# A change to a kernel

A Trainium2 kernel in raw Bass for eight cores. Each change is traced through the code before it is run; then its result is given, and at the end why.

## The inputs

From the reference program:

~~~python
D_MODEL = 1024
BATCH = 8
SEQ = 2048
DEPTH = 1
MEM_LEN = 256
ROPE_THETA = 500000.0
EPS = 1e-6
NEG = -1e30
Q_BLOCK = 128
N_BRANCH = 3
BRANCH_WIDTH = 512
A_HEADS = 8
A_HEAD_DIM = 64
A_ROT = A_HEAD_DIM // 4
IDX_HEADS = 8
IDX_DIM = 64
TOPK_MAX = 256
B_HEADS = 8
B_NOPE = 64
B_ROPE = 32
B_VDIM = 64
B_QK = B_NOPE + B_ROPE
B_Q_RANK = 384
B_KV_RANK = 256
M_HEADS = 4
M_HEAD_DIM = 128
SPLITS = (
    A_HEADS * A_HEAD_DIM,
    A_HEADS * A_HEAD_DIM,
    A_HEADS * A_HEAD_DIM,
    IDX_HEADS * IDX_DIM,
    IDX_DIM,
    IDX_HEADS,
    BRANCH_WIDTH,
    B_Q_RANK,
    B_KV_RANK,
    B_ROPE,
    BRANCH_WIDTH,
    M_HEADS * M_HEAD_DIM,
    BRANCH_WIDTH,
    N_BRANCH * D_MODEL,
)
D_IN = (4 * A_HEADS * A_HEAD_DIM + IDX_DIM + IDX_HEADS + BRANCH_WIDTH
        + B_Q_RANK + B_KV_RANK + B_ROPE + BRANCH_WIDTH
        + M_HEADS * M_HEAD_DIM + BRANCH_WIDTH + N_BRANCH * D_MODEL)
def setup_inputs(seed: int = 0) -> dict:
    key = jax.random.key(seed)
    ks = jax.random.split(key, 24)
    f32 = jnp.float32
    def w(k, shape, fan_in):
        return jax.random.normal(k, shape, f32) * (fan_in ** -0.5)
    def gain(k, shape):
        return 1.0 + 0.02 * jax.random.normal(k, shape, f32)
    x = jax.random.normal(ks[0], (BATCH, SEQ, D_MODEL), f32)
    mem = jax.random.normal(ks[1], (BATCH, MEM_LEN, D_MODEL), f32)
    offsets = jax.random.randint(ks[2], (BATCH, 1), 0, 4096, dtype=jnp.int32)
    positions = offsets + jnp.arange(SEQ, dtype=jnp.int32)[None, :]
    return {
        "x": x,
        "mem": mem,
        "positions": positions,
        "g_norm": gain(ks[3], (DEPTH, D_MODEL)),
        "w_in": w(ks[4], (DEPTH, D_MODEL, D_IN), D_MODEL),
        "g_qn_a": gain(ks[5], (DEPTH, A_HEAD_DIM)),
        "g_kn_a": gain(ks[6], (DEPTH, A_HEAD_DIM)),
        "g_cq": gain(ks[7], (DEPTH, B_Q_RANK)),
        "g_ckv": gain(ks[8], (DEPTH, B_KV_RANK)),
        "w_uq": w(ks[9], (DEPTH, B_Q_RANK, B_HEADS * B_QK), B_Q_RANK),
        "w_ukv": w(ks[10], (DEPTH, B_KV_RANK, B_HEADS * (B_NOPE + B_VDIM)), B_KV_RANK),
        "g_qn_b": gain(ks[11], (DEPTH, B_QK)),
        "g_kn_b": gain(ks[12], (DEPTH, B_QK)),
        "g_mem": gain(ks[13], (DEPTH, D_MODEL)),
        "w_mem_kv": w(ks[14], (DEPTH, D_MODEL, 2 * M_HEADS * M_HEAD_DIM), D_MODEL),
        "g_qn_m": gain(ks[15], (DEPTH, M_HEAD_DIM)),
        "g_kn_m": gain(ks[16], (DEPTH, M_HEAD_DIM)),
        "w_branch": w(ks[17], (DEPTH, N_BRANCH, BRANCH_WIDTH, D_MODEL), BRANCH_WIDTH),
        "w_out": w(ks[18], (DEPTH, D_MODEL, D_MODEL), D_MODEL),
    }
~~~

## The kernel

This version passes the check below. Parts that the changes do not touch are left out, as marked.

~~~python
from contextlib import ExitStack
import numpy as np
import concourse.bass as bass
import concourse.mybir as mybir
from concourse.alu_op_type import AluOpType as ALU
from concourse.bass_utils import run_bass_kernel_spmd
F32 = mybir.dt.float32
BF16 = mybir.dt.bfloat16
I32 = mybir.dt.int32
AF = mybir.ActivationFunctionType
AX = mybir.AxisListType
S = 2048
D = 1024
NT = 16
# ... lines 15 to 24 left out
def build_program():
# ... lines 26 to 41 left out
    pe, act, dve, pool, sp = nc.tensor, nc.scalar, nc.vector, nc.gpsimd, nc.sync
    with ExitStack() as es:
        uniq = [0]
        def sbt(stack, name, shape, dt):
            uniq[0] += 1
            return stack.enter_context(nc.sbuf_tensor("sb%d_%s" % (uniq[0], name), list(shape), dt))
        def ring(stack, name, shape, dt, n):
            return [sbt(stack, name, shape, dt) for _ in range(n)]
        def sig(name):
            return Sig(nc, es, name)
        pairs = [es.enter_context(nc.psum_tensor("bank%d" % k, [128, 2, 512], F32)) for k in range(4)]
# ... lines 53 to 60 left out
        def weave(parts):
            left = [[lo, k, gen, lo, hi] for k, (gen, lo, hi) in enumerate(parts)]
            while left:
                part = min(left, key=lambda p: (p[0], p[1]))
# ... lines 65 to 69 left out
        def run(*stages):
            for name in ("sp", "pool", "pe", "act", "dve"):
                weave([(gens[name], lo, hi) for gens, leave, lo, hi in stages if name in gens])
            for gens, leave, lo, hi in stages:
                leave()
            barrier()
        gk = sbt(es, "gk", [128, 27], F32)
        gh = sbt(es, "gh", [128, 96], F32)
        identb = sbt(es, "identb", [128, 128], BF16)
# ... lines 79 to 94 left out
        pl = sig("pool_own")
        def pl_inc(inst):
            inst.then_inc(pl.s, 1)
            pl.b += 1
            return pl.b
        def ac_inc(inst):
            inst.then_inc(ac.s, 1)
            ac.b += 1
            return ac.b
# ... lines 104 to 109 stand in the diff
                    sp.dma_start(out=t[:], in_=d_[:, :]).then_inc(const_ld[k].s, 16)
                yield 0.01
            def dve_const():
                dve.wait_ge(const_ld[0].s, 16)
                dve.tensor_copy(out=identb[:], in_=cstf[:, 0:128]).then_inc(ident_ready.s, 1)
                dve.memset(epst[:], EPS).then_inc(ident_ready.s, 1)
                yield 0.05
                dve.tensor_scalar(out=cbig[:], in0=cstf[:, 128:256], scalar1=BIG, scalar2=None, op0=ALU.mult)
                dve.tensor_copy(out=tri01[:], in_=cstf[:, 280:408])
# ... lines 119 to 121 left out
                n = dv_inc(dve.tensor_copy(out=posf[:], in_=posi[:]))
                yield 0.1
                dve.wait_ge(dv.s, n)
                n = dv_inc(dve.tensor_tensor(out=u_t[:], in0=posf[:].unsqueeze(2).to_broadcast([128, NT, 24]),
                                             in1=invf.unsqueeze(1).to_broadcast([128, NT, 24]), op=ALU.mult))
                for k, shift in enumerate((0.0, 0.25)):
# ... lines 128 to 134 left out
                    n = dv_inc(dve.tensor_copy(out=ki_t[:], in_=vk))
                    yield at + 0.1
                    dve.wait_ge(dv.s, n)
                    n = dv_inc(dve.tensor_copy(out=kf_t[:], in_=ki_t[:]))
                    yield at + 0.15
                    dve.wait_ge(dv.s, n)
                    n = dv_inc(dve.tensor_tensor(out=vk, in0=vk, in1=kf_t[:], op=ALU.subtract))
                    yield at + 0.2
                    dve.wait_ge(dv.s, n)
                    n = dv_inc(dve.tensor_scalar(out=m1_t[:], in0=vk, scalar1=0.5, scalar2=None, op0=ALU.is_gt))
                    yield at + 0.25
                    dve.wait_ge(dv.s, n)
                    n = dv_inc(dve.tensor_tensor(out=vk, in0=vk, in1=m1_t[:], op=ALU.subtract))
                    yield at + 0.3
                    dve.wait_ge(dv.s, n)
                    n = dv_inc(dve.tensor_scalar(out=m1_t[:], in0=vk, scalar1=-0.5, scalar2=None, op0=ALU.is_lt))
                    yield at + 0.35
                    dve.wait_ge(dv.s, n)
# ... lines 153 to 166 stand in the diff
        wb = ring(es, "wb", [128, 8, 512], BF16, 2)
        stg_ld = [sig("stg_ld0"), sig("stg_ld1")]
        stg_free = [sig("stg_free0"), sig("stg_free1")]
        w_ready = [sig("w_ready0"), sig("w_ready1")]
        w_free = [sig("w_free0"), sig("w_free1")]
        W = {"ki": (win_d, C_KI, 72, GK_NORM, 0), "qi": (win_d, C_QI, 512, GK_NORM, 1), "va": (win_d, C_VA, 512, GK_NORM, 0),
             "za": (win_d, C_ZA, 512, GK_NORM, 1), "ka": (win_d, C_KA, 512, GK_NORM, 0), "qa": (win_d, C_QA, 512, GK_NORM, 1),
# ... lines 174 to 177 left out
        for n_ in W:
            W_USE[n_] = sum(1 for m_ in W_USE if W[m_][4] == W[n_][4]) + 1
# ... lines 180 to 182 left out
        def load_stage(names, blocks=()):
            todo = []
            for name in names:
                src, c0, ncols, gain, k = W[name]
                for s0 in range(0, ncols, 128):
                    n = min(128, ncols - s0)
                    todo.append((src[0:1024, c0 + s0:c0 + s0 + n], 8, n, wb[k][:, 0:8, s0:s0 + n], gain,
                                 w_ready[k] if s0 + n == ncols else None, (w_free[k], W_USE[name] - 1) if s0 == 0 and W_USE[name] > 1 else None))
            todo += list(blocks)
            use_of = []
            for _ in todo:
                k = chunk_no[0] % 2
                chunk_no[0] += 1
                stg_loads[k] += 1
                use_of.append((k, stg_uses[k], stg_loads[k]))
                stg_uses[k] += 1
            def sp_load():
                for m, (src_ap, kch, n, dst_ap, gain, ready, after) in enumerate(todo):
                    k, use, loads = use_of[m]
                    if use > 0:
                        sp.wait_ge(stg_free[k].s, use)
                    sp.dma_start(out=stg[k][:, 0:kch, 0:n], in_=src_ap.rearrange("(kc p) n -> p kc n", p=128)).then_inc(stg_ld[k].s, 16)
                    yield (m + 1) / len(todo)
            def pool_load():
                for m, (src_ap, kch, n, dst_ap, gain, ready, after) in enumerate(todo):
                    k, use, loads = use_of[m]
                    if after is not None:
                        pool.wait_ge(after[0].s, after[1])
                    pool.wait_ge(stg_ld[k].s, 16 * loads)
                    if gain is None:
                        pool.tensor_copy(out=dst_ap, in_=stg[k][:, 0:kch, 0:n]).then_inc(stg_free[k].s, 1)
                    else:
                        pool.tensor_tensor(out=dst_ap, in0=stg[k][:, 0:kch, 0:n], in1=gain[:, 0:kch].unsqueeze(2).to_broadcast([128, kch, n]),
                                           op=ALU.mult).then_inc(stg_free[k].s, 1)
                    if ready is not None:
                        pool.wait_ge(stg_free[k].s, use + 1)
                        pool.sem_inc(ready.s, 1)
                    yield (m + 1) / len(todo)
            return {"sp": sp_load(), "pool": pool_load()}, lambda: None
        def pe_weight(name):
            k = W[name][4]
            pe.wait_ge(w_ready[k].s, W_USE[name])
            return wb[k]
        def pe_weight_done(name):
            pe.drain().then_inc(w_free[W[name][4]].s, 1)
        def pe_mm(ps_ap, lhs_of, rhs_of, kch):
            for kc in range(kch):
                inst = pe.matmul(ps_ap, lhsT=lhs_of(kc), rhs=rhs_of(kc), start=(kc == 0), stop=(kc == kch - 1))
# ... lines 231 to 257 stand in the diff
                    u = t - 3
                    if u >= 0:
# ... lines 260 to 290 stand in the diff
                    yield (t + 1) / (N + 3)
            def dve_rows():
                for t in range(N + 3):
                    v = t - 2
                    if 0 <= v < N:
# ... lines 296 to 304 stand in the diff
                    yield (t + 1) / (N + 3)
            return {"sp": sp_rows(), "pe": pe_rows(), "act": act_rows(), "dve": dve_rows()}, lambda: None
        tb_own = sig("tb_own")
        def pool_tables(Ct, St, f0, half, gain):
            cosv = COS[:, :, f0:f0 + half]
            sinv = SIN[:, :, f0:f0 + half]
            C4 = Ct[:].rearrange("p i (a d) -> p i a d", a=2)
            if gain is None:
                pool.tensor_copy(out=C4, in_=cosv.unsqueeze(2).to_broadcast([128, NT, 2, half]))
                pool.tensor_copy(out=St[:, :, half:2 * half], in_=sinv)
                inst = pool.tensor_scalar(out=St[:, :, 0:half], in0=sinv, scalar1=-1.0, scalar2=None, op0=ALU.mult)
                inst.then_inc(tb_own.s, 1)
                tb_own.b += 1
                return
            g1 = gain[:, 0:half].unsqueeze(1).to_broadcast([128, NT, half])
            g2 = gain[:, half:2 * half].unsqueeze(1).to_broadcast([128, NT, half])
            pool.tensor_tensor(out=C4[:, :, 0, :], in0=cosv, in1=g1, op=ALU.mult)
            pool.tensor_tensor(out=C4[:, :, 1, :], in0=cosv, in1=g2, op=ALU.mult)
            pool.tensor_tensor(out=St[:, :, half:2 * half], in0=sinv, in1=g1, op=ALU.mult)
            pool.tensor_tensor(out=St[:, :, 0:half], in0=sinv, in1=g2, op=ALU.mult).then_inc(tb_own.s, 1)
            tb_own.b += 1
            pool.wait_ge(tb_own.s, tb_own.b)
            pool.tensor_scalar(out=St[:, :, 0:half], in0=St[:, :, 0:half], scalar1=-1.0, scalar2=None, op0=ALU.mult).then_inc(tb_own.s, 1)
            tb_own.b += 1
        def tables_stage(items):
            def pool_make():
                for k, it in enumerate(items):
                    pool_tables(*it)
                    yield (k + 1) / len(items)
            return {"pool": pool_make()}, lambda: None
        kx_x = sig("kx_x")
        kx_bf = sig("kx_bf")
# ... lines 337 to 385 stand in the diff
                    n = dv_inc(dve.tensor_tensor(out=m2[t % 2][:, :, 8:16], in0=X[:, :, 0:8], in1=SI[:, i0:i0 + 2, 8:16], op=ALU.mult))
# ... lines 387 to 398 stand in the diff
        lh_rs = sig("lh_rs")
        lh_raw = sig("lh_raw")
        lh_free = sig("lh_free")
        lh_rot = sig("lh_rot")
        lh_tr = sig("lh_tr")
        lh_out = sig("lh_out")
        def heads_stage(st, name, X, srcT, N, H, d, rot, factor, dstT, gcol):
            hb = ring(st, "lhhb", [128, 2, 512], BF16, 2)
            sq = ring(st, "lhsq", [128, 2 * H, d], F32, 2) if factor is None else None
            ss = ring(st, "lhss", [128, 2 * H], F32, 2) if factor is None else None
            rs = ring(st, "lhrs", [128, 2 * H], F32, 2) if factor is None else None
            rw = rot[2] if rot is not None else 0
            rf = ring(st, "lhrf", [128, 2 * H, rw], F32, 2) if rot is not None else None
            m1 = ring(st, "lhm1", [128, 2 * H, rw], F32, 2) if rot is not None else None
            m2 = ring(st, "lhm2", [128, 2 * H, rw], F32, 2) if rot is not None else None
# ... lines 414 to 416 left out
            nx = len(X)
            def heads(ap):
                return ap.rearrange("p a (h d) -> p (a h) d", h=H)
# ... lines 420 to 444 left out
            def act_heads():
                for t in range(L):
                    if t < N and factor is None:
# ... lines 448 to 450 left out
                        act.activation(out=sq[t % 2][:], in_=heads(X[t % nx][:]), func=AF.Square).then_inc(lh_sq.s, 1)
                    u = t - 2
                    if 0 <= u < N:
                        act.wait_ge(lh_tr.s, lo[lh_tr] + u + 1)
                        src = pairs[2][:].rearrange("p a (b t) -> p (a b) t", b=2)
                        dst = dstT[:, 0:4, u * 256:(u + 1) * 256]
                        if gcol is None:
                            act.activation(out=dst, in_=src, func=AF.Copy).then_inc(lh_out.s, 1)
                        else:
                            act.activation(out=dst, in_=src, func=AF.Identity, scale=gcol).then_inc(lh_out.s, 1)
                    if t < N and factor is None:
# ... lines 462 to 466 left out
                        act.activation(out=rs[t % 2][:], in_=rs[t % 2][:], func=AF.Exp, scale=-0.5).then_inc(lh_rs.s, 1)
                    yield (t + 1) / L
            def dve_heads():
                for t in range(L):
                    v = t - 1
                    if 0 <= v < N:
# ... lines 473 to 481 left out
                        if rot is not None:
                            if v >= 2:
                                dve.wait_ge(lh_rot.s, lo[lh_rot] + v - 1)
                            dve.tensor_tensor(out=rf[v % 2][:], in0=x3[:, :, 0:rw], in1=f.unsqueeze(2).to_broadcast([128, 2 * H, rw]), op=ALU.mult).then_inc(lh_raw.s, 1)
                        dve.tensor_tensor(out=heads(hb[v % 2][:])[:, :, rw:d], in0=x3[:, :, rw:d], in1=f.unsqueeze(2).to_broadcast([128, 2 * H, d - rw]), op=ALU.mult).then_inc(lh_free.s, 1)
                    if t < N and factor is None:
                        dve.wait_ge(lh_sq.s, lo[lh_sq] + t + 1)
                        dve.tensor_reduce(out=ss[t % 2][:], in_=sq[t % 2][:], axis=AX.X, op=ALU.add).then_inc(lh_ss.s, 1)
                    yield (t + 1) / L
            def pool_heads():
                C, S_, _ = rot
                half = rw // 2
                pool.wait_ge(tb_own.s, tb_own.b)
                for t in range(L):
                    v = t - 1
                    if 0 <= v < N:
# ... lines 498 to 500 left out
                        S1 = S_[:, 2 * v:2 * v + 2, 0:half].unsqueeze(2).to_broadcast([128, 2, H, half])
                        S2 = S_[:, 2 * v:2 * v + 2, half:rw].unsqueeze(2).to_broadcast([128, 2, H, half])
# ... lines 503 to 507 left out
                        pool.wait_ge(pl.s, n)
                        pool.tensor_tensor(out=heads(hb[v % 2][:])[:, :, 0:rw], in0=m1[v % 2][:], in1=m2[v % 2][:], op=ALU.add).then_inc(lh_rot.s, 1)
# ... lines 510 to 528 left out
        def plain_stage(items):
# ... lines 530 to 533 left out
            def pe_plain():
                for n, (it, u, first, last) in enumerate(units):
# ... lines 536 to 539 left out
                    if it[0] == "silu":
                        b, t = u // 4, u % 4
                        pe_mm(pairs[3][:, n % 2, :], lambda kc: w[:, kc, b * 128:(b + 1) * 128], lambda kc: hT[:, kc, t * 512:(t + 1) * 512], 8).then_inc(vg_mm.s, 1)
                    else:
                        pe_mm(pairs[3][:, n % 2, :], lambda kc: it[2][:, kc, u * 128:(u + 1) * 128], lambda kc: w[:, kc, 0:512], 8).then_inc(vg_mm.s, 1)
# ... lines 545 to 547 left out
            def act_plain():
                for n, (it, u, first, last) in enumerate(units):
# ... lines 550 to 553 left out
                    else:
                        act.activation(out=it[4](u), in_=pairs[3][:, n % 2, :], func=AF.Copy).then_inc(vg_out.s, 1)
# ... lines 556 to 569 left out
        def attention_stage(st, steps, pe_score_pass, pe_value_pass, span_of, scale, mask_of, yTn):
# ... lines 571 to 574 left out
            N = len(steps)
# ... lines 576 to 586 left out
            def pe_values(n):
                k = block_of[n]
                if masked[n]:
                    pe.wait_ge(at_m.s, b_m + sum(masked[:n + 1]))
# ... lines 591 to 604 left out
            def act_attention():
                for n in range(N + LAG + 1):
                    if n < N:
# ... lines 608 to 611 left out
                        act.activation(out=pT[n % NP][:, :, lo:hi], in_=pairs[n % 2][:, :, lo:hi], func=AF.Exp, scale=float(scale)).then_inc(at_p.s, 1)
                    m = n - LAG - 1
                    if m >= 0 and m == last[block_of[m]]:
# ... lines 615 to 620 left out
                        act.activation(out=rec[k % 2][:], in_=lnd[k % 2][:], func=AF.Exp, scale=-1.0).then_inc(at_r.s, 1)
                    yield (n + 1) / L
            def dve_attention():
                for n in range(N + LAG + 1):
                    if n < N and masked[n]:
                        mask, lo, hi = mask_of(steps[n])
                        dve.wait_ge(at_p.s, b_p + n + 1)
                        dve.tensor_tensor(out=pT[n % NP][:, :, lo:hi], in0=pT[n % NP][:, :, lo:hi],
                                          in1=mask.unsqueeze(1).to_broadcast([128, 2, hi - lo]), op=ALU.mult).then_inc(at_m.s, 1)
# ... lines 630 to 670 left out
                lo, hi = causal_span(step)
                for h in range(2):
                    pe.matmul(po[h * 64:(h + 1) * 64, 0, lo:hi], lhsT=vals[:, j, 2 * b + h, :], rhs=p_[:, h, lo:hi], start=start, stop=stop, skip_group_check=True)
                for h in range(2):
                    inst = pe.matmul(po[h * 64:(h + 1) * 64, 1, lo:hi], lhsT=ones[:, 0:64], rhs=p_[:, h, lo:hi], start=start, stop=stop, skip_group_check=True)
                return inst
            return value_pass
# ... lines 678 to 695 stand in the diff
        es_va = ExitStack()
        qiT = sbt(es_va, "qiT", [128, 4, S], BF16)
        vau = qiT[:].rearrange("p b (i h d) -> p (b i) h d", h=8, d=64)
        es_mask = ExitStack()
        maskT = sbt(es_mask, "maskT", [128, 40 * 512], BF16)
        def mask_at(j, i):
            o_ = mt_off[i // 4] + j * 512 + (i % 4) * 128
            return maskT[:, o_:o_ + 128]
        with ExitStack() as pi:
            kiT = sbt(pi, "kiT", [128, 1, S], BF16)
            bst = sbt(pi, "bst", [128, 14, 4, 6], F32)
            wabs = bst[:].rearrange("p a b c -> p (a b c)")[:, 0:NT * 8].rearrange("p (i h) -> p i h", h=8)
            wsgn = sbt(pi, "wsgn", [128, NT, 8], F32)
            with ExitStack() as pk:
# ... lines 710 to 717 stand in the diff
            AGRP = [(15, 12), (14, 13, 11)]
            ACOL = [(9, 11), (11, 14)]
            VGRP = list(range(2, 11))
            row_off = {i: sum((x + 1) * 128 for x in range(2, i)) for i in TILES}
            irow_all = sbt(pi, "irow", [128, row_off[15] + 2048], F32)
            scr = sbt(pi, "scr", [128, 6784], BF16)
            NR = 4
# ... lines 725 to 728 left out
            mv = sbt(pi, "bmv", [128, 14, 2], F32)
            sd = sbt(pi, "bsd", [128, 14], F32)
            mid = sbt(pi, "bmid", [128, 14], F32)
            low = sbt(pi, "blow", [128, 14], F32)
            stp = sbt(pi, "bstp", [128, 14], F32)
            goal = sbt(pi, "bgoal", [128, 14], F32)
            bctr = sbt(pi, "bctr", [128, 14], F32)
            bwid = sbt(pi, "bwid", [128, 14], F32)
# ... lines 737 to 756 left out
            NS = 4 * NB
# ... lines 758 to 762 left out
            on_act = [(4 * (n + 1)) // 7 > (4 * n) // 7 for n in range(NS)]
            LAGI = 3
            LI = NS + LAGI + 3
            def wait_relu(e, n):
                if on_act[n]:
                    e.wait_ge(ix_ra.s, sum(on_act[:n + 1]))
                else:
                    e.wait_ge(ix_rd.s, n + 1 - sum(on_act[:n + 1]))
# ... lines 771 to 821 left out
            def act_index():
                for n in range(NS + LAGI + 1):
# ... lines 824 to 830 left out
                    if m >= 0 and m % 4 == 3:
# ... lines 832 to 834 left out
                        act.activation(out=row(i)[:, k0:k0 + width(b)], in_=pairs[3][:, b % 2, 0:width(b)], func=AF.Copy).then_inc(ix_row.s, 1)
# ... lines 836 to 861 left out
            def act_deviation():
# ... lines 863 to 866 left out
                act.activation(out=sd[:], in_=sd[:], func=AF.Exp, scale=0.5).then_inc(ix_sd.s, 1)
# ... lines 868 to 876 left out
            def act_search():
                m = 0
                for k in range(NBIS):
                    yield (k + 2) / (NBIS + 3)
                    for g in range(2):
                        if k > 0:
                            act.wait_ge(ix_mid[g].s, k)
                        for i in AGRP[g]:
# ... lines 885 to 887 left out
                            act.activation(out=ja[m % 2][:, 0:(i + 1) * 128], in_=row(i), func=AF.Sign, bias=mid[:, c:c + 1], scale=-1.0, accum_out=cnt[:, c:c + 1]).then_inc(ix_cnt.s, 1)
                            m += 1
            def pool_search():
                n = 0
                for k in range(NBIS):
                    for g in range(2):
# ... lines 894 to 897 left out
                        pool.wait_ge(pl.s, n)
                        n = pl_inc(pool.tensor_scalar(out=hit[:, a:b], in0=hit[:, a:b], scalar1=0.0, scalar2=None, op0=ALU.is_le))
                        pool.wait_ge(pl.s, n)
                        n = pl_inc(pool.tensor_tensor(out=hit[:, a:b], in0=hit[:, a:b], in1=stp[:, a:b], op=ALU.mult))
                        pool.wait_ge(pl.s, n)
                        pool.tensor_tensor(out=mid[:, a:b], in0=hit[:, a:b], in1=low[:, a:b], op=ALU.add).then_inc(ix_mid[g].s, 1)
                        if k < NBIS - 1:
                            n = pl_inc(pool.tensor_scalar(out=stp[:, a:b], in0=stp[:, a:b], scalar1=0.5, scalar2=None, op0=ALU.mult))
                            pool.wait_ge(pl.s, n)
                            n = pl_inc(pool.tensor_scalar(out=hit[:, a:b], in0=stp[:, a:b], scalar1=-0.5 if k < NBIS - 2 else -1.0, scalar2=None, op0=ALU.mult))
                            pool.wait_ge(pl.s, n)
                            pool.wait_ge(ix_mid[g].s, k + 1)
                            n = pl_inc(pool.tensor_tensor(out=low[:, a:b], in0=hit[:, a:b], in1=mid[:, a:b], op=ALU.add))
                            pool.wait_ge(pl.s, n)
# ... lines 912 to 953 left out
            def take_quad(e, n):
# ... lines 955 to 957 left out
                dst = maskT[:, mt_off[i // 4] + j0 * 512:mt_off[i // 4] + (j0 + nb) * 512].rearrange("p (j q) -> p j q", j=nb)[:, :, (i % 4) * 128:(i % 4) * 128 + 128]
                src = banks[n % 4][:, 0:nb * 128].rearrange("p (j q) -> p j q", j=nb)
                e.wait_ge(ix_tr.s, n + 1)
                if e is act:
                    act.activation(out=dst, in_=src, func=AF.Copy).then_inc(ixT_act.s, 1)
                else:
                    dve.tensor_copy(out=dst, in_=src).then_inc(ixT_dve.s, 1)
# ... lines 965 to 1019 left out
        def latent_stage(st, cqT, ckvT, krope):
            sq = ring(st, "cxsq", [128, 384], BF16, 2)
            rb = ring(st, "cxrb", [128, 640], BF16, 2)
            ss = sbt(st, "cxss", [128, 2, NT], F32)
            rs = sbt(st, "cxrs", [128, 2, NT], F32)
            L = NT + 4
            def pe_latent():
                wq = pe_weight("cq")
                wk = pe_weight("ckv")
                for t in range(L):
                    if t < NT:
# ... lines 1031 to 1033 left out
                        pe_mm(pairs[t % 3][:, 1, 0:288], lambda kc: hT[:, kc, t * 128:(t + 1) * 128], lambda kc: wk[:, kc, 0:288], 8).then_inc(cx_x.s, 1)
# ... lines 1035 to 1045 left out
            def act_latent():
                for t in range(L):
                    if t < NT:
                        X = pairs[t % 3]
# ... lines 1050 to 1058 left out
                        act.activation(out=rs[:, :, t], in_=rs[:, :, t], func=AF.Exp, scale=-0.5).then_inc(cx_rs.s, 1)
                    yield (t + 1) / L
            def dve_latent():
                for t in range(L):
                    v = t - 1
                    if 0 <= v < NT:
                        X = pairs[v % 3]
# ... lines 1066 to 1069 left out
                        dve.tensor_scalar(out=rb[v % 2][:, 384:640], in0=X[:, 1, 0:256], scalar1=rs[:, 1, v:v + 1], scalar2=None, op0=ALU.mult).then_inc(cx_bf.s, 1)
# ... lines 1071 to 1091 left out
        def latent_heads_stage(st, srcT, w, kch, keys, dstT, gcol, tab, krg, krss, vals):
            hb = ring(st, "bhhb", [128, 8, 96], BF16, 2)
            sd = 64 if keys else 96
            sq = ring(st, "bhsq", [128, 8, sd], F32, 2)
            ss = ring(st, "bhss", [128, 8], F32, 2)
            rs = ring(st, "bhrs", [128, 8], F32, 2)
            rf = None if keys else ring(st, "bhrf", [128, 8, 32], F32, 2)
            m1 = None if keys else ring(st, "bhm1", [128, 8, 32], F32, 2)
            m2 = None if keys else ring(st, "bhm2", [128, 8, 32], F32, 2)
# ... lines 1101 to 1104 left out
            def evac_on_act(u):
                return (u * n_act) // 16 < ((u + 1) * n_act) // 16
            def pe_latent_heads():
                for t in range(L):
                    if t < NT:
# ... lines 1110 to 1114 left out
                        pe_mm(pairs[t % 2][:, 1, 0:NW], lambda kc: srcT[:, kc, t * 128:(t + 1) * 128], lambda kc: w[:, kc, 512:512 + NW], kch).then_inc(bh_x.s, 1)
# ... lines 1116 to 1130 left out
            def act_latent_heads():
                for t in range(L):
                    if t < NT:
                        X = pairs[t % 2]
# ... lines 1135 to 1139 left out
                        act.activation(out=sq[t % 2][:, :, 0:64], in_=X[:, 0, :].rearrange("p (h d) -> p h d", h=8), func=AF.Square).then_inc(bh_sq.s, 1)
                        if keys:
                            act.activation(out=vals[:, t, :, :], in_=X[:, 1, :].rearrange("p (h d) -> p h d", h=8), func=AF.Copy).then_inc(bh_v.s, 1)
                    u = t - 2
                    if 0 <= u < NT and evac_on_act(u):
                        act.wait_ge(bh_tr.s, lo[bh_tr] + u + 1)
                        act.activation(out=dstT[0:96, :, u * 128:(u + 1) * 128], in_=pairs[2][0:96, :, :].rearrange("p a (b t) -> p (a b) t", t=128), func=AF.Identity,
                                       scale=gcol[0:96, :]).then_inc(bh_outa.s, 1)
                    if t < NT:
# ... lines 1149 to 1155 left out
                        act.activation(out=rs[t % 2][:], in_=rs[t % 2][:], func=AF.Exp, scale=-0.5).then_inc(bh_rs.s, 1)
                    yield (t + 1) / L
            def dve_latent_heads():
                for t in range(L):
                    v = t - 1
                    if 0 <= v < NT:
                        X = pairs[v % 2]
# ... lines 1163 to 1170 left out
                        else:
                            if v >= 2:
                                dve.wait_ge(bh_rot.s, lo[bh_rot] + v - 1)
                            dve.tensor_tensor(out=rf[v % 2][:], in0=X[:, 1, 0:256].rearrange("p (h d) -> p h d", h=8), in1=f.to_broadcast([128, 8, 32]), op=ALU.mult).then_inc(bh_raw.s, 1)
                        dve.tensor_tensor(out=hb[v % 2][:, :, 0:64], in0=X[:, 0, :].rearrange("p (h d) -> p h d", h=8), in1=f.to_broadcast([128, 8, 64]), op=ALU.mult).then_inc(bh_free.s, 1)
# ... lines 1176 to 1184 left out
            def pool_latent_heads():
                C, S_ = tab
# ... lines 1187 to 1224 left out
        def memory_stage(st, hb, sq):
            ss = sbt(st, "mkss", [128, 8], F32)
            rs = sbt(st, "mkrs", [128, 8], F32)
            X = pairs[3]
# ... lines 1229 to 1276 left out
        with ExitStack() as pb:
# ... lines 1278 to 1280 left out
            with ExitStack() as pl_:
# ... lines 1282 to 1286 left out
                pk = ExitStack()
# ... lines 1288 to 1368 left out
        for half in range(2):
# ... lines 1370 to 1391 left out
        with ExitStack() as pf:
# ... lines 1393 to 1432 left out
            def dve_merge():
                own = {}
                for m, (dc, tc, n) in enumerate(units):
# ... lines 1436 to 1440 left out
                    dst = macc[u_ % 2] if n == 0 else tmp[n - 1]
# ... lines 1442 to 1485 left out
def _host_consts():
# ... lines 1487 to 1493 left out
    invf = (np.concatenate([fa, fb]).astype(np.float64) / (2 * np.pi)).astype(np.float32)
    c01t = np.where(q <= k, 1.0, 0.0).astype(np.float32)
    cst = np.concatenate([ident, cb, np.broadcast_to(invf[None, :], (128, 24)), c01t], axis=1)
    return np.ascontiguousarray(cst, dtype=np.float32)
def kernel(x, mem, positions, g_norm, w_in, g_qn_a, g_kn_a, g_cq, g_ckv, w_uq, w_ukv,
# ... lines 1499 to 1507 left out
    def pair_rows(g):
        return np.tile(np.concatenate([one[:16], g[16:64]]), 2)
# ... lines 1510 to 1531 left out
~~~

## The check

Each version is built for the chip and then run in the instruction-level simulator with its race detector on. The run must end, and the outputs must be finite and agree with the reference within bounds. A version can fail by a data race, a semaphore race, a deadlock, NaN or inf, wrong values, a read of memory that it has not written, or a refusal by the build. The simulator fills memory that was never written with NaN and refuses most reads of bytes that still belong to an earlier tile. The race detector takes semaphore waits and drains, with what follows from them, as order. Queue order serves between TensorE's matmuls and transposes, except in the row-tile case below; on another engine it does not order a compute instruction's write after an earlier compute instruction's read, whatever the distance. It also counts as data races, when nothing orders them, two engines on one PSUM bank and 32-partition quadrant, reads included; two matmuls from different row tiles of one tiling mode into one bank and quadrant; and two Pool instructions in which different Q7 cores both read or both write the same 16 partitions, the cores being counted from each operand's start partition. A wait on an engine's compute instruction covers its earlier compute instructions. Most reads of SBUF or PSUM bytes last written under another tensor's name are refused, padding included.

## Change 1, to the kernel above

~~~diff
--- before.py
+++ after.py
@@ -104,6 +104,7 @@
         const_ld = [sig("const_ld%d" % k) for k in range(4)]
         ident_ready = sig("ident_ready")
         turn_ready = sig("turn_ready")
+        trig_ready = sig("trig_ready")
         def const_stage():
             def sp_const():
                 for k, (t, d_) in enumerate(((cstf, cst_d), (gk, gk_d), (posi, pos_d), (gh, gh_d))):
@@ -153,14 +154,15 @@
                     dve.tensor_tensor(out=vk, in0=vk, in1=m1_t[:], op=ALU.add).then_inc(turn_ready.s, 1)
             def act_const():
                 act.wait_ge(ident_ready.s, 2)
-                yield 1.01
+                yield 0.95
                 for k, dst in enumerate((SIN, COS)):
                     act.wait_ge(turn_ready.s, k + 1)
-                    act.activation(out=dst[:], in_=v_t[:, k, :, :], func=AF.Sin, scale=float(2 * np.pi * (1 - 1e-6)))
+                    act.activation(out=dst[:], in_=v_t[:, k, :, :], func=AF.Sin, scale=float(2 * np.pi * (1 - 1e-6))).then_inc(trig_ready.s, 1)
                 act.wait_ge(const_ld[1].s, 16)
                 act.wait_ge(const_ld[3].s, 16)
             def pool_const():
                 pool.wait_ge(const_ld[1].s, 16)
+                pool.wait_ge(trig_ready.s, 2)
                 yield 0.01
             return {"sp": sp_const(), "dve": dve_const(), "act": act_const(), "pool": pool_const()}, lambda: None
         stg = ring(es, "stg", [128, 8, 128], F32, 2)
@@ -231,27 +233,33 @@
             return inst
         hT = sbt(es, "hT", [128, 8, S], BF16)
         memT = sbt(es, "memT", [128, 8, 256], BF16)
-        rx_ld = [sig("rx_ld%d" % k) for k in range(4)]
+        rx_ld = [sig("rx_ld%d" % k) for k in range(6)]
         rx_rs = sig("rx_rs")
         rx_bf = sig("rx_bf")
         rx_tr = sig("rx_tr")
         rx_act = sig("rx_act")
         rx_dve = sig("rx_dve")
+        NX = 6
+        def evac_on_act(u):
+            return u % 3 == 0
+        def wait_hT(e, i):
+            k = sum(evac_on_act(x) for x in range(i + 1))
+            e.wait_ge(rx_act.s, k)
+            if i + 1 > k:
+                e.wait_ge(rx_dve.s, i + 1 - k)
         def rows_stage(st):
-            xin = ring(st, "xin", [128, D], F32, 4)
+            xin = ring(st, "xin", [128, D], F32, NX)
             sq = ring(st, "sq", [128, D], BF16, 2)
             rb = ring(st, "rb", [128, D], BF16, 3)
             ss = sbt(st, "ss", [128, 18], F32)
             rs = sbt(st, "rs", [128, 18], F32)
             N = 18
-            def on_act(t):
-                return t % 4 == 0
             def sp_rows():
                 for t in range(N):
-                    if t >= 4:
-                        sp.wait_ge(rx_bf.s, t - 3)
+                    if t >= NX:
+                        sp.wait_ge(rx_bf.s, t - NX + 1)
                     src = x_d[t * 128:(t + 1) * 128, :] if t < NT else mem_d[(t - NT) * 128:(t - NT + 1) * 128, :]
-                    sp.dma_start(out=xin[t % 4][:], in_=src).then_inc(rx_ld[t % 4].s, 16)
+                    sp.dma_start(out=xin[t % NX][:], in_=src).then_inc(rx_ld[t % NX].s, 16)
                     yield (t + 1) / (N + 3)
             def pe_rows():
                 for t in range(N + 3):
@@ -260,31 +268,28 @@
                         if u == 0:
                             pe.wait_ge(ident_ready.s, 2)
                         pe.wait_ge(rx_bf.s, u + 1)
-                        if u >= 3:
-                            if on_act(u - 3):
-                                pe.wait_ge(rx_act.s, (u - 3) // 4 + 1)
-                            else:
-                                pe.wait_ge(rx_dve.s, u - 2 - ((u - 3) // 4 + 1))
+                        if u >= 2:
+                            wait_hT(pe, u - 2)
                         for b in range(8):
-                            inst = pe.matmul(pairs[u % 3][:, b // 4, (b % 4) * 128:(b % 4 + 1) * 128], lhsT=rb[u % 3][:, b * 128:(b + 1) * 128], rhs=identb[:, :], start=True, stop=True)
+                            inst = pe.matmul(pairs[2 + u % 2][:, b // 4, (b % 4) * 128:(b % 4 + 1) * 128], lhsT=rb[u % 3][:, b * 128:(b + 1) * 128], rhs=identb[:, :], start=True, stop=True)
                         inst.then_inc(rx_tr.s, 1)
                     yield (t + 1) / (N + 3)
             def evac_views(u):
-                src = pairs[u % 3][:].rearrange("p a (b t) -> p (a b) t", t=128)
+                src = pairs[2 + u % 2][:].rearrange("p a (b t) -> p (a b) t", t=128)
                 dst = hT[:, :, u * 128:(u + 1) * 128] if u < NT else memT[:, :, (u - NT) * 128:(u - NT + 1) * 128]
                 return dst, src
             def act_rows():
                 for t in range(N + 3):
                     if t < N:
-                        act.wait_ge(rx_ld[t % 4].s, 16 * (t // 4 + 1))
-                        n = ac_inc(act.activation(out=sq[t % 2][:], in_=xin[t % 4][:], func=AF.Square, accum_out=ss[:, t:t + 1]))
+                        act.wait_ge(rx_ld[t % NX].s, 16 * (t // NX + 1))
+                        n = ac_inc(act.activation(out=sq[t % 2][:], in_=xin[t % NX][:], func=AF.Square, accum_out=ss[:, t:t + 1]))
                         if t % 2 == 1:
                             act.wait_ge(ac.s, n)
                             n = ac_inc(act.activation(out=rs[:, t - 1:t + 1], in_=ss[:, t - 1:t + 1], func=AF.Ln, bias=epst[:], scale=1.0 / D))
                             act.wait_ge(ac.s, n)
                             act.activation(out=rs[:, t - 1:t + 1], in_=rs[:, t - 1:t + 1], func=AF.Exp, scale=-0.5).then_inc(rx_rs.s, 1)
                     u = t - 3
-                    if u >= 0 and on_act(u):
+                    if u >= 0 and evac_on_act(u):
                         act.wait_ge(rx_tr.s, u + 1)
                         dst, src = evac_views(u)
                         act.activation(out=dst, in_=src, func=AF.Copy).then_inc(rx_act.s, 1)
@@ -296,9 +301,9 @@
                         dve.wait_ge(rx_rs.s, v // 2 + 1)
                         if v >= 3:
                             dve.wait_ge(rx_tr.s, v - 2)
-                        dve.tensor_scalar(out=rb[v % 3][:], in0=xin[v % 4][:], scalar1=rs[:, v:v + 1], scalar2=None, op0=ALU.mult).then_inc(rx_bf.s, 1)
+                        dve.tensor_scalar(out=rb[v % 3][:], in0=xin[v % NX][:], scalar1=rs[:, v:v + 1], scalar2=None, op0=ALU.mult).then_inc(rx_bf.s, 1)
                     u = t - 3
-                    if u >= 0 and not on_act(u):
+                    if u >= 0 and not evac_on_act(u):
                         dve.wait_ge(rx_tr.s, u + 1)
                         dst, src = evac_views(u)
                         dve.tensor_copy(out=dst, in_=src).then_inc(rx_dve.s, 1)
@@ -337,49 +342,48 @@
         kx_tr = sig("kx_tr")
         kx_out = sig("kx_out")
         kx_w = sig("kx_w")
+        kx_abs = sig("kx_abs")
         def index_keys_stage(st, CI, SI, kiT, wall, wabs, wsgn):
             hb = ring(st, "kxhb", [128, 2, 2, 64], BF16, 2)
             m1 = ring(st, "kxm1", [128, 2, 16], F32, 2)
             m2 = ring(st, "kxm2", [128, 2, 16], F32, 2)
             N = NT // 2
+            bank = pairs[1][:, 1, :]
+            X = bank[:, 0:144].rearrange("p (a c) -> p a c", a=2)
+            T = bank[:, 256:512]
             def pe_keys():
                 w = pe_weight("ki")
-                for t in range(N + 2):
-                    if t < N:
-                        if t >= 2:
-                            pe.wait_ge(kx_bf.s, t - 1)
-                        for a in range(2):
-                            i = 2 * t + a
-                            inst = pe_mm(pairs[t % 2][:, a, 0:72], lambda kc: hT[:, kc, i * 128:(i + 1) * 128], lambda kc: w[:, kc, 0:72], 8)
-                        inst.then_inc(kx_x.s, 1)
-                    u = t - 1
-                    if 0 <= u < N:
-                        pe.wait_ge(kx_bf.s, u + 1)
-                        if u >= 2:
-                            pe.wait_ge(kx_out.s, u - 1)
-                        for a in range(2):
-                            inst = pe.matmul(pairs[2][:, u % 2, a * 128:(a + 1) * 128], lhsT=hb[u % 2][:, a, :, :].rearrange("p a d -> p (a d)"), rhs=identb[:, :], start=True, stop=True)
-                        inst.then_inc(kx_tr.s, 1)
-                    yield (t + 1) / (N + 2)
+                for t in range(N):
+                    wait_hT(pe, 2 * t + 1)
+                    if t >= 1:
+                        pe.wait_ge(kx_out.s, t)
+                    for a in range(2):
+                        i = 2 * t + a
+                        inst = pe_mm(X[:, a, :], lambda kc: hT[:, kc, i * 128:(i + 1) * 128], lambda kc: w[:, kc, 0:72], 8)
+                    inst.then_inc(kx_x.s, 1)
+                    yield (t + 0.5) / N
+                    pe.wait_ge(kx_bf.s, t + 1)
+                    for a in range(2):
+                        inst = pe.matmul(T[:, a * 128:(a + 1) * 128], lhsT=hb[t % 2][:, a, :, :].rearrange("p a d -> p (a d)"), rhs=identb[:, :], start=True, stop=True)
+                    inst.then_inc(kx_tr.s, 1)
+                    yield (t + 1) / N
                 pe_weight_done("ki")
             def act_keys():
-                for t in range(N + 2):
-                    u = t - 1
-                    if 0 <= u < N:
-                        act.wait_ge(kx_tr.s, u + 1)
-                        act.activation(out=kiT[:, 0, u * 256:(u + 1) * 256], in_=pairs[2][:, u % 2, 0:256], func=AF.Copy).then_inc(kx_out.s, 1)
-                    yield (t + 1) / (N + 2)
-                act.wait_ge(kx_bf.s, N)
-                act.activation(out=wabs, in_=wall, func=AF.Abs, scale=float(64 ** -0.5 * 8 ** -0.5))
+                for t in range(N):
+                    act.wait_ge(kx_w.s, t + 1)
+                    act.activation(out=wabs[:, 2 * t:2 * t + 2, :], in_=wall[:, 2 * t:2 * t + 2, :], func=AF.Abs, scale=float(64 ** -0.5 * 8 ** -0.5)).then_inc(kx_abs.s, 1)
+                    yield (t + 0.5) / N
+                    act.wait_ge(kx_tr.s, t + 1)
+                    act.activation(out=kiT[:, 0, t * 256:(t + 1) * 256], in_=T, func=AF.Copy).then_inc(kx_out.s, 1)
+                    yield (t + 1) / N
             def dve_keys():
                 dve.wait_ge(tb_own.s, tb_own.b)
                 for t in range(N):
-                    X = pairs[t % 2]
                     i0 = 2 * t
                     dve.wait_ge(kx_x.s, t + 1)
                     if t >= 2:
                         dve.wait_ge(kx_tr.s, t - 1)
-                    dve.tensor_copy(out=wall[:, i0:i0 + 2, :], in_=X[:, :, 64:72])
+                    dve.tensor_copy(out=wall[:, i0:i0 + 2, :], in_=X[:, :, 64:72]).then_inc(kx_w.s, 1)
                     dve.tensor_copy(out=hb[t % 2][:, :, :, 16:64], in_=X[:, :, 16:64].unsqueeze(2).to_broadcast([128, 2, 2, 48]))
                     dve.tensor_tensor(out=m1[t % 2][:], in0=X[:, :, 0:16], in1=CI[:, i0:i0 + 2, :], op=ALU.mult)
                     dve.tensor_tensor(out=m2[t % 2][:, :, 0:8], in0=X[:, :, 8:16], in1=SI[:, i0:i0 + 2, 0:8], op=ALU.mult)
@@ -387,12 +391,96 @@
                     dve.wait_ge(dv.s, n)
                     dve.tensor_tensor(out=hb[t % 2][:, :, :, 0:16], in0=m1[t % 2][:].unsqueeze(2).to_broadcast([128, 2, 2, 16]),
                                       in1=m2[t % 2][:].unsqueeze(2).to_broadcast([128, 2, 2, 16]), op=ALU.add).then_inc(kx_bf.s, 1)
-                    yield (t + 1) / (N + 2)
+                    yield (t + 1) / N
                 dve.wait_ge(kx_bf.s, N)
                 n = dv_inc(dve.tensor_scalar(out=wsgn, in0=wall, scalar1=0.0, scalar2=2.0, op0=ALU.is_ge, op1=ALU.mult))
                 dve.wait_ge(dv.s, n)
                 dve.tensor_scalar(out=wsgn, in0=wsgn, scalar1=-1.0, scalar2=None, op0=ALU.add)
             return {"pe": pe_keys(), "act": act_keys(), "dve": dve_keys()}, lambda: None
+        iq_x = sig("iq_x")
+        iq_raw = sig("iq_raw")
+        iq_free = sig("iq_free")
+        iq_rot = sig("iq_rot")
+        iq_tr = sig("iq_tr")
+        iq_out = sig("iq_out")
+        def index_queries_stage(st, CI, SI, wabs, qiT):
+            hb = ring(st, "iqhb", [128, 2, 512], BF16, 2)
+            rf = ring(st, "iqrf", [128, 2, 8, 16], F32, 2)
+            m1 = ring(st, "iqm1", [128, 2, 8, 16], F32, 2)
+            m2 = ring(st, "iqm2", [128, 2, 8, 16], F32, 2)
+            N = NT // 2
+            X = pairs[0]
+            T = pairs[1][:, 0, :]
+            def heads(ap):
+                return ap.rearrange("p a (h d) -> p a h d", h=8)
+            def pe_queries():
+                w = pe_weight("qi")
+                for t in range(N + 1):
+                    if t < N:
+                        wait_hT(pe, 2 * t + 1)
+                        if t >= 1:
+                            pe.wait_ge(iq_free.s, t)
+                        for a in range(2):
+                            i = 2 * t + a
+                            inst = pe_mm(X[:, a, :], lambda kc: hT[:, kc, i * 128:(i + 1) * 128], lambda kc: w[:, kc, 0:512], 8)
+                        inst.then_inc(iq_x.s, 1)
+                    yield (t + 0.4) / (N + 1)
+                    u = t - 1
+                    if u >= 0:
+                        pe.wait_ge(iq_free.s, u + 1)
+                        pe.wait_ge(iq_rot.s, u + 1)
+                        for half in range(2):
+                            k = 2 * u + half
+                            if k >= 1:
+                                pe.wait_ge(iq_out.s, k)
+                            for b in range(2):
+                                for a in range(2):
+                                    inst = pe.matmul(T[:, b * 256 + a * 128:b * 256 + (a + 1) * 128], lhsT=hb[u % 2][:, a, (2 * half + b) * 128:(2 * half + b + 1) * 128],
+                                                     rhs=identb[:, :], start=True, stop=True)
+                            inst.then_inc(iq_tr.s, 1)
+                            yield (t + 0.7 + 0.3 * half) / (N + 1)
+                pe_weight_done("qi")
+            def act_queries():
+                for t in range(1, N + 1):
+                    u = t - 1
+                    for half in range(2):
+                        yield (t + 0.4 + 0.3 * half) / (N + 1)
+                        act.wait_ge(iq_tr.s, 2 * u + half + 1)
+                        act.activation(out=qiT[:, 2 * half:2 * half + 2, u * 256:(u + 1) * 256], in_=T.rearrange("p (b t) -> p b t", b=2), func=AF.Copy).then_inc(iq_out.s, 1)
+            def dve_queries():
+                for v in range(N):
+                    f = wabs[:, 2 * v:2 * v + 2, :].unsqueeze(3)
+                    x4 = heads(X[:])
+                    dve.wait_ge(kx_abs.s, v + 1)
+                    dve.wait_ge(iq_x.s, v + 1)
+                    if v >= 2:
+                        dve.wait_ge(iq_tr.s, 2 * (v - 1))
+                        dve.wait_ge(iq_rot.s, v - 1)
+                    for a in range(2):
+                        inst = dve.tensor_tensor(out=rf[v % 2][:, a, :, :], in0=x4[:, a, :, 0:16], in1=f[:, a, :, :].to_broadcast([128, 8, 16]), op=ALU.mult)
+                    inst.then_inc(iq_raw.s, 1)
+                    for a in range(2):
+                        inst = dve.tensor_tensor(out=heads(hb[v % 2][:])[:, a, :, 16:64], in0=x4[:, a, :, 16:64], in1=f[:, a, :, :].to_broadcast([128, 8, 48]), op=ALU.mult)
+                    inst.then_inc(iq_free.s, 1)
+                    yield (v + 1) / (N + 1)
+            def pool_queries():
+                pool.wait_ge(tb_own.s, tb_own.b)
+                for v in range(N):
+                    C = CI[:, 2 * v:2 * v + 2, :].unsqueeze(2).to_broadcast([128, 2, 8, 16])
+                    S1 = SI[:, 2 * v:2 * v + 2, 0:8].unsqueeze(2).to_broadcast([128, 2, 8, 8])
+                    S2 = SI[:, 2 * v:2 * v + 2, 8:16].unsqueeze(2).to_broadcast([128, 2, 8, 8])
+                    pool.wait_ge(iq_raw.s, v + 1)
+                    pool.tensor_tensor(out=m1[v % 2][:], in0=rf[v % 2][:], in1=C, op=ALU.mult)
+                    pool.tensor_tensor(out=m2[v % 2][:, :, :, 0:8], in0=rf[v % 2][:, :, :, 8:16], in1=S1, op=ALU.mult)
+                    n = pl_inc(pool.tensor_tensor(out=m2[v % 2][:, :, :, 8:16], in0=rf[v % 2][:, :, :, 0:8], in1=S2, op=ALU.mult))
+                    if v >= 2:
+                        pool.wait_ge(iq_tr.s, 2 * (v - 1))
+                    pool.wait_ge(pl.s, n)
+                    for a in range(2):
+                        inst = pool.tensor_tensor(out=heads(hb[v % 2][:])[:, a, :, 0:16], in0=m1[v % 2][:, a, :, :], in1=m2[v % 2][:, a, :, :], op=ALU.add)
+                    inst.then_inc(iq_rot.s, 1)
+                    yield (v + 1) / (N + 1)
+            return {"pe": pe_queries(), "act": act_queries(), "dve": dve_queries(), "pool": pool_queries()}, lambda: None
         lh_x = sig("lh_x")
         lh_sq = sig("lh_sq")
         lh_ss = sig("lh_ss")
@@ -678,18 +766,6 @@
         def part(stage, lo=0.0, hi=1.0):
             gens, leave = stage
             return gens, leave, lo, hi
-        rx0 = ExitStack()
-        cstf = sbt(rx0, "cstf", [128, 408], F32)
-        posi = sbt(rx0, "posi", [128, NT], I32)
-        invf = cstf[:, 256:280]
-        posf = sbt(rx0, "posf", [128, NT], F32)
-        u_t = sbt(rx0, "rp_u", [128, NT, 24], F32)
-        v_t = sbt(rx0, "rp_v", [128, 2, NT, 24], F32)
-        ki_t = sbt(rx0, "rp_ki", [128, NT, 24], I32)
-        kf_t = sbt(rx0, "rp_kf", [128, NT, 24], F32)
-        m1_t = sbt(rx0, "rp_m1", [128, NT, 24], F32)
-        run(part(const_stage()), part(rows_stage(rx0)), part(load_stage(["ki", "qi"]), 0.3, 1.0))
-        rx0.close()
         yT = [None, None, None]
         yT[0] = sbt(es, "yT0", [128, 4, S], BF16)
         mt_off = {c: sum(4 * x + 4 for x in range(c)) * 512 for c in range(4)}
@@ -710,8 +786,18 @@
                 CI = sbt(pk, "CI", [128, NT, 16], F32)
                 SI = sbt(pk, "SI", [128, NT, 16], F32)
                 wall = sbt(pk, "wall", [128, NT, 8], F32)
-                run(part(tables_stage([(CI, SI, 0, 8, None)]), -1.0, -0.5), part(index_keys_stage(pk, CI, SI, kiT, wall[:], wabs, wsgn[:])))
-                run(part(heads_stage(pk, "qi", [pairs[0], pairs[1], pairs[3]], hT, NT // 2, 8, 64, (CI, SI, 16), wabs, qiT, None)))
+                cstf = sbt(pk, "cstf", [128, 408], F32)
+                posi = sbt(pk, "posi", [128, NT], I32)
+                invf = cstf[:, 256:280]
+                posf = sbt(pk, "posf", [128, NT], F32)
+                u_t = sbt(pk, "rp_u", [128, NT, 24], F32)
+                v_t = sbt(pk, "rp_v", [128, 2, NT, 24], F32)
+                ki_t = sbt(pk, "rp_ki", [128, NT, 24], I32)
+                kf_t = sbt(pk, "rp_kf", [128, NT, 24], F32)
+                m1_t = sbt(pk, "rp_m1", [128, NT, 24], F32)
+                run(part(const_stage(), -1.0, 0.02), part(rows_stage(pk), 0.0, 0.85), part(tables_stage([(CI, SI, 0, 8, None)]), 0.03, 0.04),
+                    part(load_stage(["ki", "qi"]), 0.05, 0.3), part(index_keys_stage(pk, CI, SI, kiT, wall[:], wabs, wsgn[:]), 0.23, 0.95),
+                    part(index_queries_stage(pk, CI, SI, wabs, qiT), 0.25, 1.0))
             TILES = list(range(2, NT))
             COL = {i: i - 2 for i in range(2, 11)}
             COL.update({15: 9, 12: 10, 14: 11, 13: 12, 11: 13})
~~~

### Trace

1. Hunks in order.
 - `trig_ready` is a new semaphore. The `act_const` yield goes from 1.01 to 0.95, the two Sin activations increment `trig_ready`, and Pool waits for 2.
 - Rows: the `xin` ring goes from 4 to 6 slots with six load semaphores. Transposes move to `pairs[2 + u % 2]`. ACT evacuates when `u % 3 == 0`. `wait_hT` is new.
 - `index_keys_stage` now lives in one bank, `pairs[1][:, 1, :]` (X at columns 0:144, T at 256:512), with new `kx_abs` and newly used `kx_w`.
 - `index_queries_stage` is new. X is `pairs[0]`, T is `pairs[1][:, 0, :]`, and the six `iq_*` semaphores go with it.
 - The `rx0` block and its run are removed. Its tiles move to `pk`, and one `run` joins six parts with ranges const (-1, 0.02), rows (0, 0.85), tables (0.03, 0.04), load (0.05, 0.3), keys (0.23, 0.95), queries (0.25, 1.0).

2. Const and tables. ACT's Sin segment lands at about -1 + 1.02·0.95 = -0.031, before rows at 0. DVE's const work waits on nothing from rows, and its first rows wait (`rx_rs`) is at t=2, 0.081. The exact `at` values are left out. Pool waits `trig_ready` 2 at -1, then makes CI and SI at 0.03. `tb_own.b` is read when Pool is already emitted, since `run` goes in the order sp, pool, pe, act, dve, so the DVE wait is for 1. The order of COS/SIN writes before Pool reads is closed by `pool.wait_ge(trig_ready.s, 2)`.

3. Rows. `xin[t % 6]` at t=6 waits `rx_bf` 1, that is v=0, whose DVE op had waited `rx_rs`, so ACT's Square is also done. `pairs[2]` at u=2 waits `wait_hT(pe, 0)`: k=1, `rx_act` 1, and no DVE wait. At u=3, `wait_hT(pe, 1)` gives `rx_act` 1 and `rx_dve` 1. At u=17, i=15 gives k=6 and `rx_dve` 10; evacuations up to 15 on ACT are 0,3,6,9,12,15, six of them. The counts agree. `rb[v % 3]` waits `rx_tr` v-2, the transpose of v-3.

4. Keys bank: can two engines meet in `pairs[1][:, 1, :]`? PE writes X after `kx_out` t (ACT has read T of t-1), DVE reads X after `kx_x`, PE writes T after `kx_bf` t+1, and ACT reads T after `kx_tr`. One engine holds the bank at a time. The second `start=True` clears written-bits over the bank but not data, as the Trainium skill's PSUM page states, and the a=0 sum is already complete. No conflict.

5. Queries buffers. For v=2, DVE writes `rf[0]` and `hb[0]` after `iq_tr` 2 (both halves of u=0) and `iq_rot` 1. Pool rewrites `m1[0]` after `iq_raw` 3, which follows DVE's wait on `iq_rot` 1, so Pool's own earlier read is complete. PE rewrites T for k after `iq_out` k, and X after `iq_free` t. The shape of `f[:, a, :, :]` is [128, 8, 1], broadcast to 16 and 48. These hold.

6. Now queue order, since several of the six parts share each engine. `weave` takes the part with the smallest position and starts it at `lo`. The update is left out (lines 65 to 69), but the printed tuple holds `lo, hi` and the yields are fractions, so the position is taken as lo + (hi - lo)·yield. Does every wait point to something not behind it on its own queue?

7. Load: SP m=2 at 0.15 waits `stg_free` 1 from Pool m=0 at 0.05. Pool's m=4 at 0.25 comes from part 3, ahead of queries, part 5. Rows: PE segment t waits on DVE segment t-1, and DVE segment t waits on ACT segment t-1. These are forward.

8. Keys alone: PE, DVE and ACT step t at 0.23 + 0.72·t/8 = 0.23 + 0.09t, with transposes 0.045 later. The chain `kx_x`, `kx_w`, `kx_bf`, `kx_tr`, `kx_out` runs forward. `wait_hT(pe, 2t+1)` needs rows segment 2t+4 at 0.0405·(2t+4): t=0 0.162 against 0.23, t=7 0.729 against 0.86. Forward.

9. DVE carries both `dve_keys` and `dve_queries`. Queries yield `(v + 1) / (N + 1)` with N=8, so step v stands at 0.25 + 0.75·v/9 = 0.25 + 0.0833v. Keys yield `(t + 1) / N`.
 - v=0: keys 0.23, queries 0.25.
 - v=1: 0.32, 0.333.
 - v=2: 0.41, 0.417.
 - v=3: 0.50, 0.50, a tie that part index gives to keys unless rounding differs.
 - v=4: keys 0.59, queries 0.5833. Queries come first.
 - v=7: keys 0.86, queries 0.833.
 The question is whether queries step 4 needs keys step 4.

10. It does. Queries v=4 issues `dve.wait_ge(kx_abs.s, v + 1)`, that is 5. `kx_abs` is raised once per trip of `act_keys`, and trip t=4 first runs `act.wait_ge(kx_w.s, t + 1)`, 5. The fifth `kx_w` comes only from `dve.tensor_copy(out=wall[:, i0:i0 + 2, :], ...).then_inc(kx_w.s, 1)` of `dve_keys` t=4, which stands behind the waiting queries step on the same DVE queue. DVE waits for ACT, and ACT waits for DVE. ACT has no other source for the fifth increment; each semaphore has that one incrementer.

11. Could other work release it? Rows on DVE, PE and ACT never touch `kx_w` or `kx_abs`. The printed code never clears or raises them elsewhere. The wait blocks DVE's in-order queue, so `dve_keys` t=4 is never reached. PE then sticks at `kx_bf` 5 and ACT at `kx_w` 5.

12. Rest, briefly. Space: `xin` 24 KiB, `sq` 4, `rb` 6, moved const tiles about 11, hT 32, mask 40, qiT 16, yT0 16, `wb` 16, `stg` 8 and smaller ones sum to roughly 190 KiB, with `irow` only allocated after `pk`. The closure names `cstf` and `v_t` are still locals of `build_program`, assigned before `const_stage()` is called. Pool has no PSUM operand.

13. Weighing. No earlier race or refusal was found in the printed lines. The cycle at v=4 is fixed by the emission order and occurs on every schedule, well before the index outputs are complete. The one dependence on an unseen line is the linear position update. The forecast is a deadlock between DVE queries step 4 and DVE keys step 4 through ACT.

Verdict before the run: it deadlocks (chance of passing: 5 in 100).

### Result

The version deadlocked.

~~~text
DeadlockException: Deadlock detected!
simulate(): machine quiescent with 5 timeline(s) still parked — deadlock:
  Core 0: ACT waits for DVE, DVE waits for ACT.
  Core 0: ACT is stuck at I-887 (EventSemaphore, just before kernel.py:374): kx_w (Sem135) is 4 and must be >= 5. DVE I-1109 (TensorCopy, kernel.py:386) would add 1, but comes 10 instructions after I-1099, where DVE is stuck; 3 more instructions would add to it.
  Core 0: DVE is stuck at I-1099 (EventSemaphore, just after kernel.py:309): kx_abs (Sem136) is 4 and must be >= 5. ACT I-888 (Activation, kernel.py:374) would add 1, but comes 1 instruction after I-887, where ACT is stuck; 3 more instructions would add to it.
  Core 0: SP is stuck at I-1203 (EventSemaphore, just before kernel.py:206): stage_end (Sem100) is 1 and must be >= 5. PL I-1197 (Drain, just before kernel.py:863) would add 1, but comes 32 instructions after I-135, where PL is stuck; 63 more instructions would add to it.
  Core 0: PL is stuck at I-135 (EventSemaphore, just before kernel.py:473): iq_raw (Sem138) is 4 and must be >= 5. DVE I-1104 (TensorTensor, kernel.py:460) would add 1, but comes 5 instructions after I-1099, where DVE is stuck; 3 more instructions would add to it.
  Core 0: PE is stuck at I-550 (EventSemaphore, just before kernel.py:367): kx_bf (Sem132) is 4 and must be >= 5. DVE I-1115 (TensorTensor, kernel.py:392) would add 1, but comes 16 instructions after I-1099, where DVE is stuck; 3 more instructions would add to it.
~~~

## Trying a fix

Steps 9 to 11 hold: DVE I-1099 is queries v=4, wanting `kx_abs` 5, ten instructions ahead of keys t=4's `kx_w` (I-1109), which ACT I-887 needs. PE, PL and SP follow. Keys' step must not exceed 0.75/9 on DVE.

~~~diff
--- before.py
+++ after.py
@@ -797,5 +797,5 @@
                 m1_t = sbt(pk, "rp_m1", [128, NT, 24], F32)
                 run(part(const_stage(), -1.0, 0.02), part(rows_stage(pk), 0.0, 0.85), part(tables_stage([(CI, SI, 0, 8, None)]), 0.03, 0.04),
-                    part(load_stage(["ki", "qi"]), 0.05, 0.3), part(index_keys_stage(pk, CI, SI, kiT, wall[:], wabs, wsgn[:]), 0.23, 0.95),
+                    part(load_stage(["ki", "qi"]), 0.05, 0.3), part(index_keys_stage(pk, CI, SI, kiT, wall[:], wabs, wsgn[:]), 0.23, 0.89),
                     part(index_queries_stage(pk, CI, SI, wabs, qiT), 0.25, 1.0))
             TILES = list(range(2, NT))
~~~

Keys t now stands at 0.23 + 0.0825t, queries v at 0.25 + 0.0833v, so keys lead by at least 0.02, even at 7. Rows reach their evacuations at 0.162 + 0.081t, still before keys. Counts, buffers and space are unchanged. The position formula rests on a left-out line, though the message matches it. A race or wrong value behind the deadlock could still show; the printed buffer waits appear complete. Chance of passing: 87 in 100.

The patched version passed the check.

The run confirms that the queries' waits on `kx_abs` can now be met, and the check found no other fault behind the deadlock; a chip was not tried. The patch cures the emission order and keeps all six parts in one `run`. "Keys' step must not exceed 0.75/9" is too strict: with the 0.02 head start, trip 7 stays ordered for any step below about 0.0862. The position formula guesses at lines 65 to 69.

## Why change 1 failed

Rule, from the code and message: a wait must not precede, on its own queue, an instruction that its release depends on. Before the change, keys and queries ran in separate `run` calls with a `barrier()` between them, so no queries instruction could be emitted ahead of a keys one.

A chip would hang too (not run): the Trainium skill's PSUM page calls the VectorE and ScalarE queues strict FIFO, and its debugging page lists unsatisfiable waits as a hang.

The trace in hindsight. Steps 9 and 10 decided it: both counts stood at 4, and the computed positions at trip 4 fit the order that the message shows. Step 11's stall of PE is confirmed as well.

Step 6 rested on the left-out update in `weave`, taken as linear. A stall in the fifth trip agrees with that and with the tie at trip 3 going to keys, and so does the pass of the patched version.

Step 12's total, "roughly 190 KiB", is low: its named items give about 173, and the other printed tiles (`memT`, `kiT`, the `iq` and `kx` rings, `CI`, `SI`, `bst` and others) add about 24, so about 197 before left-out tiles. The build still accepted it.

To carry over. When one of two parts interleaved onto one in-order engine by fractional position waits on the other through another engine, compute both positions for every trip: a small head start with a different step per trip can reverse midway.
